# A change to a kernel

A Trainium2 kernel in Tile. Each change is traced through the code before it is run; then its result is given, and at the end why.

## The inputs

From the reference program:

~~~python
D_MODEL = 1024
BATCH = 1
SEQ = 128
DEPTH = 2
DEC_BATCH = 1
DEC_SEQ = 256
PAST_LEN = 128
GRID_W = 64
N_EVEN = (DEPTH + 1) // 2
N_ODD = DEPTH // 2
MLA_HEADS = 8
Q_LORA = 384
KV_LORA = 256
QK_NOPE = 64
QK_ROPE = 32
V_HEAD = 64
CONV_CH = 512
CONV_W = 31
CONV_PAD = CONV_W // 2
GQA_HEADS = 16
GQA_KV_HEADS = 4
GQA_HEAD_DIM = 64
D_FF = 2816
MACARON = 0.5
N_MOD = 9
Q_BLOCK = 128
ROPE_BASE = 10000.0
EPS = 1e-6
IN_A = Q_LORA + KV_LORA + QK_ROPE + 2 * CONV_CH
MIX_A = MLA_HEADS * V_HEAD + CONV_CH
IN_C = (GQA_HEADS + 2 * GQA_KV_HEADS) * GQA_HEAD_DIM
MIX_C = GQA_HEADS * GQA_HEAD_DIM
kernel_name = 'hybrid_mla_conformer_gqa_diffusion_step'
~~~

The reference program's inputs, by name, type and shape:

~~~text
x_prompt: float32 [1, 128, 1024]
x_sample: float32 [1, 256, 1024]
cache_mla_ckv: float32 [1, 1, 128, 256]
cache_mla_krope: float32 [1, 1, 128, 32]
cache_gqa_k: float32 [1, 1, 128, 4, 64]
cache_gqa_v: float32 [1, 1, 128, 4, 64]
c: float32 [1, 1024]
c_ctx: float32 [1024]
g_ff1: float32 [2, 1024]
w_ff1_in: float32 [2, 1024, 5632]
w_ff1_out: float32 [2, 2816, 1024]
g_mix: float32 [2, 1024]
g_ff2: float32 [2, 1024]
w_ff2_in: float32 [2, 1024, 5632]
w_ff2_out: float32 [2, 2816, 1024]
w_mod: float32 [2, 1024, 9216]
b_mod: float32 [2, 9216]
w_in_a: float32 [1, 1024, 1696]
g_q_lora: float32 [1, 384]
w_q_up: float32 [1, 384, 768]
g_kv_lora: float32 [1, 256]
w_kv_up: float32 [1, 256, 1024]
w_dw: float32 [1, 31, 512]
b_dw: float32 [1, 512]
g_conv_ln: float32 [1, 512]
b_conv_ln: float32 [1, 512]
w_out_a: float32 [1, 1024, 1024]
w_in_c: float32 [1, 1024, 1536]
g_q_head: float32 [1, 64]
g_k_head: float32 [1, 64]
w_out_c: float32 [1, 1024, 1024]
g_final: float32 [1024]
~~~

## The kernel

This version passes the check below. Parts that the changes do not touch are left out, as marked.

~~~python
from collections import deque
import concourse.bass as bass
import concourse.tile as tile
from concourse import mybir
F32 = mybir.dt.float32
F32R = mybir.dt.float32r
BF16 = mybir.dt.bfloat16
I32 = mybir.dt.int32
AF = mybir.ActivationFunctionType
ALU = mybir.AluOpType
AX = mybir.AxisListType
PSUM = bass.MemoryType.PSUM
P = 128
D = 1024
ND = D // P
DFF = 2816
NF = DFF // P
NH = NF // 2
T = 384
TL = 256
TC = T - TL
TB = T + 2
UN = 2048
HW = 448
EPS = 1e-6
SEG = ((0, TL, 0), (TL, T, 1))
NRAW, NRAWM = 3, 2
PB = (4, 2, 2)
LEAD = "m0 m1 u00 x0 m2 u10 m3 u20 x1 u01 m4 m5 m6 u11 x2 m7 x3 u21"
DVD = (5,)
WORK = ("e0 m0 c0 m1 k0 i00 g0 q1 l00 e1 k1 q0 g1 a0 e2 c1 h0 a1 m2 z1 h1 j0 e3 i10 j1 f00 k2 l10 c2 g2 m3 c3 a2 f10 "
        "i20 f01 h2 l20 f11 k3 i01 j2 g3 q3 f20 l01 q2 f02 a3 z2 h3 m4 z3 j3 f21 k4 m5 f12 g4 f22 m6 i11 f03 k6 q5 "
        "f13 a4 q4 a5 h4 l11 g6 f23 h5 j4 m7 q7 j5 q6 f04 a6 i21 z4 f14 h6 z5 l21 f05 k7 g7 j6 f24 z6 f15 a7 z7 h7 "
        "f25 j7 r f06 f16 f26 t f07 f17 f27")
F0 = 5
LATE = 400
ORD = (0, 1, 4, 5, 2, 6, 3)
BG1, BG2 = 9, 9
V_GF1, V_GMIX, V_GF2, V_GFIN, V_BMOD, V_C = 0, 16, 32, 48, 56, 200
V_GQL, V_GKVL, V_BDW, V_GLN, V_BLN, V_WDW, V_GQH, V_GKH = 216, 219, 221, 225, 229, 233, 357, 358
NV = 359
K_ID, K_ONE, K_HSEL, K_COL, K_GSUM = 0, 128, 256, 288, 289
NK = 291
SH1, SC1, G1, SHM, SCM, GM, SH2, SC2, G2 = range(9)
SWAP8 = [(i // 16) * 16 + (i % 16 + 8) % 16 for i in range(32)]
SWAP16 = [(i + 16) % 32 for i in range(32)]
def pair_col(i, k):
    return (k // 4 * 8 + i * 4 + k % 4) * P
class Step:
    def __init__(self, ap=None, cols=0, split=True, mm=None, post=None, ring="raw", add=False):
        self.ap, self.cols, self.split, self.mm, self.post, self.ring = ap, cols, split, mm, post, ring
        self.add = add
        self.raw = self.buf = None
        self.parts = []
    def w(self, c, n=P):
        for c0, c1, hi, lo in self.parts:
            if c0 <= c < c1:
                return hi[:, c - c0:c - c0 + n], lo[:, c - c0:c - c0 + n]
class Trunk:
    def __init__(self, nc, tc, a):
        self.nc, self.tc, self.a = nc, tc, a
        self.mods = {}
        self.sq = {}
        self.later = []
        self.mid = []
        self.bg = []
    def run(self):
        nc, tc, a = self.nc, self.tc, self.a
        with tc.tile_pool(name="const", bufs=1) as const, \
                tc.tile_pool(name="raw", bufs=NRAW) as rawp, \
                tc.tile_pool(name="split", bufs=4) as splitp, \
                tc.tile_pool(name="tmp", bufs=2) as tmp, \
                tc.tile_pool(name="pmm", bufs=PB[0], space=PSUM) as pmm, \
                tc.tile_pool(name="ptr", bufs=PB[1], space=PSUM) as ptr, \
                tc.tile_pool(name="pax", bufs=PB[2], space=PSUM) as pax:
            self.const, self.rawp, self.splitp, self.tmp = const, rawp, splitp, tmp
            self.pmm, self.ptr, self.pax = pmm, ptr, pax
            self.body()
    def ps_mm(self):
        return self.pmm.tile([P, 512], F32, tag="mm", name="ps_mm")
    def ps_tr(self):
        return self.ptr.tile([P, 512], F32, tag="tr", name="ps_tr")
    def ps_ax(self):
        return self.pax.tile([P, 512], F32, tag="ax", name="ps_ax")
    def tb(self, tag, cols=T, bufs=None, dt=F32):
        return self.tmp.tile([P, cols], dt, tag=tag, name=tag, bufs=bufs)
    def setup(self):
        nc, a, const = self.nc, self.a, self.const
        c = lambda shape, name, dt=F32: const.tile(shape, dt, tag=name, name=name)
# ... lines 90 to 103 left out
    def pad(self, cols):
        self.nc.gpsimd.memset(self.const.tile([P, cols], F32, tag=f"pad{cols}", name="pad"), 0.0)
    def take_h(self, dt):
        return [self.const.tile([P, ND, HW], dt, tag=n, name=n) for n in ("Hh", "Hl")]
    def load_e(self):
        self.eb = self.ffnp.tile([P, 2, D], F32, tag="eb", name="eb")
        self.nc.sync.dma_start(out=self.eb, in_=self.a["cc"].unsqueeze(0).to_broadcast([P, 2, D]))
        self.nc.scalar.activation(self.eb, self.eb, AF.Silu)
    def v(self, off, n=1):
        return self.vec[:, off:off + n]
    def split_half(self, s, h):
        self.split_hi(s, h)
        self.split_lo(s, h)
    def split_hi(self, s, h):
        half = UN // 2 if s.cols in (UN, UN // 2) else (s.cols // P + 1) // 2 * P
        c0, c1 = ((0, half), (half, s.cols))[h]
        if c0 == c1:
            return
        if s.buf:
            hi, lo = (b[:, c0:c1] for b in s.buf)
        else:
            hi, lo = (self.splitp.tile([P, UN // 2], F32R, tag=t, name="w" + t)[:, :c1 - c0] for t in ("hi", "lo"))
        self.nc.scalar.copy(hi, s.raw[:, c0:c1])
        s.parts.append((c0, c1, hi, lo))
    def split_lo(self, s, h):
        if h == len(s.parts):
            return
        c0, c1, hi, lo = s.parts[h]
        raw = s.raw[:, c0:c1]
        if s.add:
            self.nc.scalar.activation(lo, raw, AF.Copy, scale=-1.0)
            self.nc.gpsimd.dma_start(out=lo.bitcast(F32), in_=raw, accum_op=ALU.add)
        else:
            self.nc.vector.tensor_tensor(out=lo, in0=raw, in1=hi.bitcast(F32), op=ALU.subtract)
    def stream(self, steps):
        depth = {"raw": NRAW, "rawm": NRAWM}
        rest = {r: deque(s for s in steps if s.ap is not None and s.ring == r and s.raw is None)
                for r in depth}
        out = {r: deque() for r in depth}
        def load():
            def one(s):
                if len(out[s.ring]) == depth[s.ring]:
                    return False
                pool = self.rawp if s.ring == "raw" else self.ffnp
                s.raw = pool.tile([P, UN], F32, tag=s.ring, name=s.ring, bufs=depth[s.ring])
                self.nc.sync.dma_start(out=s.raw[:, :s.cols], in_=s.ap)
                out[s.ring].append(s)
                return True
            for r in ("raw", "rawm"):
                if r == "rawm" and i + 4 < mod1:
# ... lines 154 to 156 left out
        i = 0
        mod1 = min([k for k, s in enumerate(steps) if s.ring == "rawm"], default=0)
        load()
        done_split = {id(s) for s in steps if s.parts}
        def split(s):
            for h in range(2):
                self.split_half(s, h)
            done_split.add(id(s))
        consumed = set()
        def retire():
            for q in out.values():
                while q and id(q[0]) in consumed:
                    q.popleft()
            load()
        prev = None
        for i, s in enumerate(steps):
            want = 0
            for x in steps[i:]:
                if x.ap is not None and x.split:
                    if id(x) not in done_split:
                        if x.raw is None:
                            break
                        split(x)
                        consumed.add(id(x))
                        retire()
                    want += 1
                    if want == 2:
                        break
            if prev is not None and prev.post:
                prev.post()
            if s.mm:
                s.mm(s)
            while self.mid:
                self.mid.pop(0)()
            if s.ap is not None and not s.split:
                consumed.add(id(s))
            retire()
# ... lines 194 to 196 left out
            prev = s
        if prev is not None and prev.post:
            prev.post()
        while self.later:
            due, self.later = self.later, []
            for f in due:
                f()
    def pop_mid(self):
        if self.mid:
            self.mid.pop(0)()
    def pop_bg(self, n):
        for _ in range(n):
            self.bg = [q for q in self.bg if q]
            if not self.bg:
                return
            q = self.bg.pop(0)
            q.popleft()()
            self.bg.insert(1, q)
    def mm3(self, out, hi, lo, rh, rl, start, stop):
        mm = self.nc.tensor.matmul
        mm(out, lhsT=lo, rhs=rh, start=start, stop=False)
        mm(out, lhsT=hi, rhs=rl, start=False, stop=False)
        mm(out, lhsT=hi, rhs=rh, start=False, stop=stop)
    def start(self, units):
        nc, tc = self.nc, self.tc
        m = self.const.tile([P, ND, 2, 2], F32, tag="mstart", name="mstart")
        for s, t in zip(units, ("Gh2", "Gl2", "Gh1")):
            s.raw = self.ffnp.tile([P, UN], F32, tag=t, name="first")
        units[2].buf = [self.ffnp.tile([P, UN], F32R, tag=t, name="w" + t) for t in ("Gh3", "Gl3")]
        self.epad = self.ffnp.tile([P, ND, 32], F32, tag="Gl1", name="epad")
# ... lines 227 to 231 left out
        self.eb = self.ffnp.tile([P, 2, D], F32, tag="eb", name="eb")
        def mod_room(d):
            if d in (1, 3, 6):
                return self.ffnp.tile([P, UN], F32, tag="rawm", name="rawm", bufs=NRAWM)
            return self.rawp.tile([P, UN], F32, tag="raw", name="raw", bufs=NRAW)
        def load(o):
            kind, i = o[0], int(o[1])
            if kind == "m":
                raws[i] = mod_room(i)
                nc.sync.dma_start(out=raws[i], in_=self.a["wm0"][i])
            elif kind == "x":
                nc.sync.dma_start(out=self.X[:, 2 * i:2 * i + 2], in_=self.a["x"][:, 2 * i:2 * i + 2])
            else:
                c = int(o[2]) * UN // 2
                nc.sync.dma_start(out=units[i].raw[:, c:c + UN // 2], in_=units[i].ap[:, c:c + UN // 2])
        def quarter(q):
            c, h = q // 2, q % 2
            ps = bank["e", q] = self.ps_tr()
            for j in range(4):
                nc.tensor.matmul(ps[:, j * P:j * P + P], rhs=self.ident, start=True, stop=True,
                                 lhsT=self.epad[:, 4 * h + j, c:c + 1].to_broadcast([P, P]))
        def spread(q):
            c, h = q // 2, q % 2
            (nc.vector.tensor_copy if h else nc.scalar.copy)(self.eb[:, c, 512 * h:512 * h + 512], bank["e", q])
        def mod(d):
            if d in DVD:
                self.rows(raws[d].rearrange("p (v k) -> p v k", v=2), m[:, d])
                return
            ps = bank[d] = self.ps_ax()
            for kk in range(2):
                for j in range(4):
                    k = 2 * j + kk
                    nc.tensor.matmul(ps[32 * j:32 * j + 32, 0:256], lhsT=self.epad[:, k, :],
                                     rhs=raws[d][:, k * 256:k * 256 + 256], start=(kk == 0), stop=(kk == 1),
                                     tile_position=(0, 32 * j))
        def keep(d):
            bank["g", d] = self.tb("g")[:, 0:256]
            nc.scalar.copy(bank["g", d], bank[d][:, 0:256])
        def turn(d):
            ps, sb = bank[d], bank["g", d]
            for h in range(2):
                nc.tensor.matmul(ps[:, 256 + 2 * h:258 + 2 * h], lhsT=sb[:, P * h:P * h + P],
                                 rhs=self.cst[:, K_GSUM:K_GSUM + 2], start=True, stop=True)
        def bias(d):
            src = m[:, d] if d in DVD else bank[d][:, 256:260].rearrange("p (v c) -> p v c", v=2)
            b = self.vec[:, V_BMOD:V_BMOD + 2 * ND].rearrange("p (v d) -> p d v", v=2)[:, d].unsqueeze(2)
            nc.vector.tensor_tensor(out=m[:, d], in0=src, in1=b.to_broadcast([P, 2, 2]), op=ALU.add)
            nc.vector.tensor_scalar(out=m[:, d, SC1], in0=m[:, d, SC1], scalar1=1.0,
                                    scalar2=self.v(V_GF1 + d), op0=ALU.add, op1=ALU.mult)
# ... lines 281 to 291 left out
    def mod_ve_steps(self, l, v):
        nc = self.nc
        st = {}
        def unit(u):
            def go(s):
                if self.eb is None:
                    self.load_e()
                if u == 0:
                    st["m"] = self.const.tile([P, ND, 2], F32, tag=f"mod{l}_{v}", name=f"mod{l}_{v}")
                raw = s.raw.rearrange("p (d k) -> p d k", d=2)
                with self.tc.high_priority(offset=-LATE):
                    self.rows(raw, st["m"][:, 2 * u:2 * u + 2])
            return go
        def post():
            m = st["m"]
            o = V_BMOD + (l * 9 + v) * ND
            nc.vector.tensor_tensor(out=m, in0=m, in1=self.vec[:, o:o + ND].unsqueeze(2).to_broadcast([P, ND, 2]),
                                    op=ALU.add)
            self.mod_finish(l, v, m)
        return [Step(self.a["wmt"][l, v, u], UN, False, unit(u), post if u == 3 else None, "rawm") for u in range(4)]
    def rows(self, raw, out):
        for i in range(2):
            for c in range(2):
                junk = raw[:, i] if c else self.ffnp.tile([P, D], BF16, tag="junk", name="junk")
                self.nc.vector.scalar_tensor_tensor(out=junk, in0=raw[:, i], scalar=1.0, in1=self.eb[:, c],
                                                    op0=ALU.mult, op1=ALU.mult, accum_out=out[:, i, c:c + 1])
    def mod_finish(self, l, v, m):
        nc = self.nc
        if v in (SC1, SCM, SC2):
            g = {SC1: V_GF1, SCM: V_GMIX, SC2: V_GF2}[v] + l * ND
            nc.vector.scalar_tensor_tensor(
                out=m, in0=m, scalar=1.0,
                in1=self.vec[:, g:g + ND].unsqueeze(2).to_broadcast([P, ND, 2]),
                op0=ALU.add, op1=ALU.mult)
        elif v in (G1, G2):
            nc.vector.tensor_scalar(out=m, in0=m, scalar1=0.5, scalar2=None, op0=ALU.mult)
        self.mods[l, v] = m
    def make_h(self, d, sh, gm):
        self.make_hi(d, sh, gm)
        self.make_lo(d, sh, gm)
    def make_hi(self, d, sh, gm):
        nc = self.nc
        nc.scalar.copy(self.Hh[:, d, T:TB], sh)
        for s0, s1, c in SEG:
            nc.scalar.activation(self.Hh[:, d, s0:s1], self.X[:, d, s0:s1], AF.Copy, scale=gm[:, c:c + 1])
    def make_lo(self, d, sh, gm):
        nc = self.nc
        nc.vector.tensor_tensor(out=self.Hl[:, d, T:TB], in0=sh, in1=self.Hh[:, d, T:TB].bitcast(F32),
                                op=ALU.subtract)
        for s0, s1, c in SEG:
            nc.vector.scalar_tensor_tensor(
                out=self.Hl[:, d, s0:s1], in0=self.X[:, d, s0:s1], scalar=gm[:, c:c + 1],
                in1=self.Hh[:, d, s0:s1].bitcast(F32), op0=ALU.mult, op1=ALU.subtract)
    def square(self, d):
        self.square_of(d)
        self.square_add(d)
    def square_of(self, d):
        sq = self.sq[d] = self.ssq if d == 0 else self.tb("sa")
        self.nc.scalar.activation(sq, self.X[:, d, :], AF.Square)
    def square_add(self, d):
        if d:
            self.nc.vector.tensor_tensor(out=self.ssq, in0=self.ssq, in1=self.sq.pop(d), op=ALU.add)
    def sum_rsqrt(self):
        ps = self.ps_ax()
        self.token_sums(ps, self.ssq)
        self.r3 = self.tb("r3", 3)
        self.rsqrt(self.r3, ps[:, 0:3], 1.0 / D)
    def token_sums(self, ps, sq):
        for t in range(3):
            self.nc.tensor.matmul(ps[:, t:t + 1], lhsT=sq[:, t * P:t * P + P], rhs=self.one, start=True, stop=True)
    def sum_spread(self):
        self.spread(self.R, self.r3)
    def sum_r(self, wide):
        if not wide:
            self.sum_rsqrt()
            self.sum_spread()
            return
        ps = self.ps_ax()
        self.nc.tensor.matmul(ps[:, :T], lhsT=self.ones, rhs=self.ssq, start=True, stop=True)
        self.rsqrt(self.R, ps[:, :T], 1.0, self.tb("t2"), self.tb("g"))
    def spread(self, out, r):
        ps = self.ps_ax()
        self.turn_rows(ps, r)
        if out is not None:
            self.nc.scalar.copy(out, ps[:, :T])
        return ps
    def turn_rows(self, ps, r):
        g = r.shape[1] // 3
        n = P // g
        for t in range(3):
            for i in range(g):
                col = r[:, g * t + i:g * t + i + 1].to_broadcast([P, n])
                if g == 1:
                    self.nc.tensor.transpose(ps[:, t * P:t * P + P], col, self.ident)
                else:
                    self.nc.tensor.matmul(ps[n * i:n * i + n, t * P:t * P + P], lhsT=col, rhs=self.ident,
                                          start=True, stop=True, tile_position=(0, n * i))
    def rsqrt(self, out, src, scale, v=None, w=None):
        ve = self.nc.vector
        if v is None:
            v, w = (self.tb(t, 24)[:, :src.shape[1]] for t in ("rsv", "rsw"))
        ve.tensor_scalar(out=v, in0=src, scalar1=scale, scalar2=EPS, op0=ALU.mult, op1=ALU.add)
        ve.tensor_scalar(out=out.bitcast(I32), in0=v.bitcast(I32), scalar1=-0.5, scalar2=float(0x5F3759DF),
                         op0=ALU.mult, op1=ALU.add)
        for _ in range(3):
            ve.tensor_tensor(out=w, in0=out, in1=out, op=ALU.mult)
            ve.scalar_tensor_tensor(out=w, in0=w, scalar=-0.5, in1=v, op0=ALU.mult, op1=ALU.mult)
            ve.scalar_tensor_tensor(out=out, in0=w, scalar=1.5, in1=out, op0=ALU.add, op1=ALU.mult)
    def resid(self, d, ps, gate, nxt):
        nc = self.nc
        for s0, s1, c in SEG:
            nc.vector.scalar_tensor_tensor(
                out=self.X[:, d, s0:s1], in0=ps[:, s0:s1], scalar=gate[:, d, c:c + 1],
                in1=self.X[:, d, s0:s1], op0=ALU.mult, op1=ALU.add)
        if nxt is not None:
            l, sh, sc = nxt
            self.make_h(d, self.mods[l, sh][:, d], self.mods[l, sc][:, d])
        self.square(d)
        if nxt is None:
            if d == 0:
                self.Xg = self.take_h(F32)[0]
            nc.scalar.activation(self.Xg[:, d, :T], self.X[:, d], AF.Copy, scale=self.v(V_GFIN + d))
        elif d == ND - 1:
            self.mid.append(lambda: self.sum_r((l, sh) != (0, SHM)))
    def ffn(self, l, which, fill_in, fill_out, nxt, first=False):
# ... lines 417 to 419 left out
        steps = []
        with self.tc.tile_pool(name=f"ffn{l}{which}", bufs=1, reuse_waits="tile") as fp:
            self.ffnp = fp
            self.eb = None
            G = {}
            def gated(f):
                i = (f + 2) // 6
                if i not in G:
                    G[i] = [fp.tile([P, 6 if i else 4, T], F32R, tag=f"{t}{i}", name=t) for t in ("Gh", "Gl")]
                return [g[:, f - max(0, 6 * i - 2)] for g in G[i]]
            def in_step(f):
                st = {}
                def upto(s, n):
                    if "p" not in st:
                        st["p"] = (self.ps_tr(), self.ps_tr()) if s.buf else (self.ps_mm(), self.ps_mm())
                        st["k"] = 0
                    for k in range(st["k"], n):
                        for i, p in enumerate(st["p"]):
                            self.mm3(p[:, :TB], *s.w(pair_col(i, k)), self.Hh[:, k, :TB], self.Hl[:, k, :TB],
                                     k == 0, k == ND - 1)
                        if k == 4:
                            self.pop_mid()
                    st["k"] = n
                def post():
                    pa, pb = st["p"]
                    ba = self.tb("ba", 2)
                    nc.vector.tensor_copy(ba, pa[:, T:TB])
                    ta = self.tb("ta")
                    nc.vector.tensor_tensor(out=ta, in0=pa[:, :T], in1=self.R, op=ALU.mult)
                    sa = self.tb("sa")
                    for s0, s1, c in SEG:
                        nc.scalar.activation(sa[:, s0:s1], ta[:, s0:s1], AF.Silu, bias=ba[:, c:c + 1])
                    bb = self.tb("bb", 2)
                    nc.vector.tensor_copy(bb, pb[:, T:TB])
                    t2 = self.tb("t2")
                    nc.vector.tensor_tensor(out=t2, in0=pb[:, :T], in1=self.R, op=ALU.mult)
                    g = self.tb("g")
                    for s0, s1, c in SEG:
                        nc.vector.scalar_tensor_tensor(
                            out=g[:, s0:s1], in0=t2[:, s0:s1], scalar=bb[:, c:c + 1], in1=sa[:, s0:s1],
                            op0=ALU.add, op1=ALU.mult)
                    self.split_to(*gated(f), g)
# ... lines 462 to 464 left out
            def out_step(d, h, st):
                def mm(s):
                    if h == 0:
                        st["p"] = self.ps_mm()
                    for k in range(NH):
                        f = h * NH + k
                        self.mm3(st["p"][:, :T], *s.w(k * P), *gated(f), f == 0, f == NF - 1)
                def post():
                    self.resid(d, st["p"], self.mods[gkey], nxt)
                return Step(wo[d, h], NH * P, True, mm, post if h else None)
# ... lines 475 to 497 left out
            self.stream(steps)
    def in_unit(self, ap, posts, get=None, before=None, after=None, add=False):
        st = {}
        def mm(s):
            if before:
                before()
            ps = [(get or self.ps_mm)() for _ in posts]
            st["p"] = ps
            for k in range(ND):
                for i, p in enumerate(ps):
                    self.mm3(p[:, :TB], *s.w(pair_col(i, k)), self.Hh[:, k, :TB], self.Hl[:, k, :TB],
                             k == 0, k == ND - 1)
                if k == 4:
                    self.pop_mid()
            if after:
                after()
        def post():
            for f, p in zip(posts, st["p"]):
                f(p)
        return Step(ap, UN, True, mm, post, add=add)
    def norm_in(self, ps, out):
        nc = self.nc
        b = self.tb("ba", 2)
        nc.vector.tensor_copy(b, ps[:, T:TB])
        t = self.tb("ta")
        nc.vector.tensor_tensor(out=t, in0=ps[:, :T], in1=self.R, op=ALU.mult)
        for s0, s1, c in SEG:
            nc.scalar.activation(out[:, s0:s1], t[:, s0:s1], AF.Identity, bias=b[:, c:c + 1])
    def split_to(self, hi, lo, src):
        self.nc.scalar.copy(hi, src)
        self.nc.vector.tensor_tensor(out=lo, in0=src, in1=hi.bitcast(F32), op=ALU.subtract)
    def rope(self, x, cos, sin, swap, out, tmp):
        nc = self.nc
        t = tmp.tile([P, TL], F32, tag="rp", name="rp", bufs=2)
        nc.vector.stream_shuffle(out=t, in_=x, mask=swap)
        nc.vector.tensor_tensor(out=t, in0=t, in1=sin, op=ALU.mult)
        nc.vector.tensor_tensor(out=out, in0=x, in1=cos, op=ALU.mult)
        nc.vector.tensor_tensor(out=out, in0=out, in1=t, op=ALU.add)
    def attention(self, heads, pairs, pool=None):
        nc = self.nc
        S = {}
        room = []
        copy = nc.vector.tensor_copy if pool else nc.scalar.copy
        def scratch(i, h):
            if pool:
                return pool.tile([P, 7 * P], F32, tag=("pr", "pt")[i], name="pr", bufs=(4, 2)[i])
            if not room:
                room.extend(t.rearrange("p a b -> p (a b)") for t in self.take_h(F32))
            n = 4 + h % 2 if i else h % 4
            return room[n // 3][:, n % 3 * 7 * P:(n % 3 + 1) * 7 * P]
        def scores(hs, part=None):
            if part is None:
                scores(hs, 0)
# ... lines 551 to 597 left out
        def values(hs, MXh, MXl, ps=None):
            q = (ps or self.ps_tr)()
            self.turn_rows(q, Rm.pop(hs[0]))
            R = self.tb("g")
# ... lines 602 to 614 left out
        groups = [list(range(i, i + 2)) for i in range(0, len(heads), 2)]
        def first():
            scores(groups[0])
            softmax(groups[0])
        def ahead(i):
            if i + 1 < len(groups):
                scores(groups[i + 1])
        def group(i, MXh, MXl, ps=None):
            turn(groups[i], ps)
            values(groups[i], MXh, MXl, ps)
            if i + 1 < len(groups):
                softmax(groups[i + 1])
            self.pop_bg(BG2)
        def rest(MXh, MXl, i0=0):
            for i in range(i0, len(groups)):
                ahead(i)
                group(i, MXh, MXl)
        def laid(MXh, MXl, i0, unit):
            with self.tc.manual_schedule(engines={mybir.EngineType.Activation, mybir.EngineType.PE}):
                for i in range(i0, len(groups)):
# ... lines 635 to 637 left out
                    turn(groups[i])
                    for hs in nxt:
                        scores(hs, 1)
                    if nxt:
                        softmax(groups[i + 1])
                    else:
                        self.split_half(unit, 0)
                        self.split_half(unit, 1)
                    values(groups[i], MXh, MXl)
        return first, rest, ahead, group, laid
    def out_steps(self, w, MXh, MXl, gate, nxt):
        steps = []
        def step(u):
            st = {}
            def mm(s):
                get = self.ps_tr if u == 2 else self.ps_mm
                st["p"] = [get(), get()]
                for k in range(ND):
                    for i, p in enumerate(st["p"]):
                        self.mm3(p[:, :T], *s.w(pair_col(i, k)), MXh[:, k], MXl[:, k], k == 0, k == ND - 1)
            def post():
                for i, p in enumerate(st["p"]):
                    self.resid(2 * u + i, p, gate(), nxt)
            return Step(w[u], UN, True, mm, post)
        return [step(u) for u in range(ND // 2)]
    def out_halves(self, w, MXh, MXl, gate, nxt):
        half = UN // 2
        sts = [{} for _ in range(3)]
        def step(u, h):
            st = sts[u]
            def mm(s):
                if h == 0:
                    get = self.ps_tr if u == 2 else self.ps_mm
                    st["p"] = [get(), get()]
                for k in range(4 * h, 4 * h + 4):
                    for i, p in enumerate(st["p"]):
                        self.mm3(p[:, :T], *s.w(pair_col(i, k) - h * half), MXh[:, k], MXl[:, k],
                                 k == 0, k == ND - 1)
            def post():
                for i, p in enumerate(st["p"]):
                    self.resid(2 * u + i, p, gate(), nxt)
            return Step(w[u][:, h * half:h * half + half], half, True, mm, post if h else None, add=True)
        last = self.out_steps(w, MXh, MXl, gate, nxt)[3]
        last.add = True
        return [step(u, 0) for u in range(3)], [step(u, 1) for u in range(3)], last
    def mixer_a(self, l, nxt):
        nc, a, tc = self.nc, self.a, self.tc
        with tc.tile_pool(name="ma", bufs=1, reuse_waits="tile") as mp:
            t1 = lambda shape, name, dt=F32: mp.tile(shape, dt, tag=name, name=name)
            qT = [t1([P, T], f"qT{h}") for h in range(8)]
            kT = [t1([P, 512], f"kT{h}") for h in range(8)]
            Vt = t1([P, 4, 512], "Vt")
            ub = [t1([P, 429], f"ub{j}") for j in range(4)]
            acc = [t1([P, 399], f"acc{j}") for j in range(4)]
            rs, nrs = t1([P, 3], "rs"), t1([P, 3], "nrs")
            with tc.tile_pool(name="map", bufs=1, reuse_waits="tile") as pp:
                t2 = lambda shape, name, dt=F32: pp.tile(shape, dt, tag=name, name=name)
                cqh, cql = t2([P, 3, T], "cqh", F32R), t2([P, 3, T], "cql", F32R)
                cat = t2([P, 2, 512], "cat")
                cath, catl = t2([P, 2, 512], "cath", F32R), t2([P, 2, 512], "catl", F32R)
                krf = t2([P, 512], "krf")
                rope = t2([P, 2, TL], "ropea")
                ropeq = t2([P, 2, T], "ropeaq")
                nc.scalar.dma_start(out=rope, in_=a["ropea"])
                nc.scalar.dma_start(out=ropeq, in_=a["ropeaq"])
                nc.scalar.dma_start(out=cat[:, :, 0:P], in_=a["cckv"])
                nc.scalar.dma_start(out=krf[:, 0:P], in_=a["ckr"])
                for j in range(4):
                    nc.gpsimd.memset(ub[j], 0.0)
                sqs = []
                def square(sums, src):
                    sq = pp.tile([P, T], F32, tag="sqq", name="sqq", bufs=4)
                    nc.scalar.activation(sq, src, AF.Square)
                    if sums:
                        nc.vector.tensor_tensor(out=sums[0], in0=sums[0], in1=sq, op=ALU.add)
                    else:
                        sums.append(sq)
                def p_cq(i):
                    def f(ps):
                        q = self.tb("t2")
                        self.norm_in(ps, q)
                        square(sqs, q)
                        g = self.v(V_GQL + i)
                        nc.scalar.activation(cqh[:, i], q, AF.Copy, scale=g)
                        nc.vector.scalar_tensor_tensor(out=cql[:, i], in0=q, scalar=g, in1=cqh[:, i].bitcast(F32),
                                                       op0=ALU.mult, op1=ALU.subtract)
                        if i == 2:
                            def sums():
                                p = self.ps_ax()
                                self.token_sums(p, sqs[0])
                                self.rsqrt(rs, p[:, 0:3], 1.0 / 384)
                                sc = float(96) ** -0.5
                                nc.vector.tensor_scalar(out=nrs, in0=rs, scalar1=-sc, scalar2=None, op0=ALU.mult)
                                nc.vector.tensor_scalar(out=rs, in0=rs, scalar1=sc, scalar2=None, op0=ALU.mult)
                            self.later.append(sums)
                    return f
                kvs = []
                def p_ckv(i):
                    def f(ps):
                        self.norm_in(ps, cat[:, i, P:512])
                        square(kvs, cat[:, i, P:512])
                        if i == 1:
                            self.later.append(ckv_norm)
                    return f
                def ckv_norm():
                    p = self.ps_ax()
                    self.token_sums(p, kvs[0])
                    rk = self.tb("sa")
                    r = self.tb("r3", 3)
                    self.rsqrt(r, p[:, 0:3], 1.0 / 256)
                    self.spread(rk, r)
                    for i in range(2):
                        nc.vector.scalar_tensor_tensor(out=cat[:, i, P:512], in0=cat[:, i, P:512],
                                                       scalar=self.v(V_GKVL + i), in1=rk, op0=ALU.mult, op1=ALU.mult)
                        nc.scalar.dma_start(out=a["o_ckv"][i], in_=cat[:, i, T:512])
                    self.split_to(cath, catl, cat)
                def p_kr(ps):
                    self.norm_in(ps, krf[:, P:512])
                    nc.scalar.dma_start(out=a["o_kr"], in_=krf[32:64, T:512])
                    self.rope(krf[:, P:T], rope[:, 0], rope[:, 1], SWAP8, krf[:, P:T], pp)
                    for h in range(8):
                        r = slice(64, P) if h % 2 == 0 else slice(0, 64)
                        nc.scalar.copy(kT[h][r, :], krf[r, :])
                def p_ua(j):
                    def f(ps):
                        b = self.tb("ba", 2)
                        nc.vector.tensor_copy(b, ps[:, T:TB])
                        t = self.tb("ta")
                        nc.vector.tensor_tensor(out=t, in0=ps[:, :T], in1=self.R, op=ALU.mult)
                        ua[j] = (t, b)
                    return f
                ua = {}
                def p_ub(j):
                    def f(ps):
                        b = self.tb("bb", 2)
                        nc.vector.tensor_copy(b, ps[:, T:TB])
                        t = self.tb("t2")
                        nc.vector.tensor_tensor(out=t, in0=ps[:, :T], in1=self.R, op=ALU.mult)
                        g = self.tb("sa")
                        for s0, s1, c in SEG:
                            nc.scalar.activation(g[:, s0:s1], t[:, s0:s1], AF.Sigmoid, bias=b[:, c:c + 1])
                        at, ab = ua[j]
                        for (s0, s1, c), o in zip(SEG, (15, 286)):
                            nc.vector.scalar_tensor_tensor(out=ub[j][:, o:o + s1 - s0], in0=at[:, s0:s1],
                                                           scalar=ab[:, c:c + 1], in1=g[:, s0:s1],
                                                           op0=ALU.add, op1=ALU.mult)
                        taps(j)
                    return f
                def taps(j):
                    w = lambda t: self.v(V_WDW + j * 31 + t)
                    src = lambda t: ub[j][:, t:t + 399]
                    def tap(t):
                        if t == 0:
                            nc.vector.tensor_scalar(out=acc[j], in0=src(t), scalar1=w(t), scalar2=self.v(V_BDW + j),
                                                    op0=ALU.mult, op1=ALU.add)
                        else:
                            nc.vector.scalar_tensor_tensor(out=acc[j], in0=src(t), scalar=w(t), in1=acc[j],
                                                           op0=ALU.mult, op1=ALU.add)
                    self.bg.append(deque(lambda t=t: tap(t) for t in range(31)))
                def q_step(u):
                    def mm(s):
                        for h in range(4):
                            p = (self.ps_tr if u else self.ps_mm)()
                            for k in range(3):
                                self.mm3(p[:, :T], *s.w((3 * h + k) * P), cqh[:, k], cql[:, k], k == 0, k == 2)
                            nc.vector.tensor_tensor(out=qT[4 * u + h], in0=p[:, :T], in1=ropeq[:, h % 2], op=ALU.mult)
                    return Step(a["wqu"][u], 1536, True, mm, add=True)
                def kv_step():
                    st = {}
                    def mm(s):
                        for pr in range(4):
                            p = self.ps_mm()
                            for k in range(2):
                                self.mm3(p, *s.w(k * 1024 + pr * P), cath[:, k], catl[:, k], k == 0, k == 1)
                            nc.scalar.copy(kT[2 * pr][0:64, :], p[0:64, :])
                            nc.scalar.copy(kT[2 * pr + 1][64:P, :], p[64:P, :])
                        first()
                        for kt in range(4):
                            p = self.ps_tr()
                            c = slice(kt * P, kt * P + P)
                            for k in range(2):
                                self.mm3(p, cath[:, k, c], catl[:, k, c], *s.w(k * 1024 + 512, 512),
                                         k == 0, k == 1)
                            nc.scalar.copy(Vt[:, kt], p)
                    return Step(a["wkvu"], UN, True, mm, add=True)
                heads = []
                for h in range(8):
                    V = lambda kt, h=h: Vt[:, kt, 64 * h:64 * h + 64]
                    heads.append((qT[h], kT[h], slice(0, P), V, rs, nrs, h // 2, h % 2))
                first, rest, _, _, _ = self.attention(heads, False)
                w = a["wia"]
                def bg(s):
                    post = s.post
                    def f():
                        if post:
                            post()
                        self.pop_bg(BG1)
                    s.post = f
                    return s
                steps = [self.in_unit(w[j], [p_ua(j), p_ub(j)], add=True) for j in range(4)]
                steps += [self.in_unit(w[4], [p_ckv(0), p_ckv(1)], add=True),
                          self.in_unit(w[5], [p_kr, p_cq(0)], add=True),
                          self.in_unit(w[6], [p_cq(1), p_cq(2)], add=True)]
                steps = [steps[i] for i in ORD]
                steps += [q_step(0), kv_step(), q_step(1)]
                self.stream([bg(s) for s in steps])
            with tc.tile_pool(name="maa", bufs=1, reuse_waits="tile") as ap:
                MXh = ap.tile([P, 8, T], F32R, tag="MXh", name="MXh")
                MXl = ap.tile([P, 8, T], F32R, tag="MXl", name="MXl")
                rest(MXh, MXl)
                self.Hh, self.Hl = self.take_h(F32R)
                self.pop_bg(1000)
                ln = [Step(mm=lambda s, f=f: f()) for f in self.conv_ln(ub, acc, MXh, MXl)]
                first, second, last = self.out_halves(a["woa"], MXh, MXl, lambda: self.mods[l, GM], nxt)
                self.stream([x for p in zip(first, ln) for x in p] + second + [last])
    def conv_ln(self, ub, acc, MXh, MXl):
        nc = self.nc
        cols = ((0, TL), (271, 399))
        sq, st = [], {}
        def centre():
            p = self.ps_ax()
            for o, (c0, c1) in ((0, cols[0]), (TL, cols[1])):
                for j in range(4):
                    nc.tensor.matmul(p[:, o:o + c1 - c0], lhsT=self.ones, rhs=acc[j][:, c0:c1],
                                     start=(j == 0), stop=(j == 3))
            for j in range(4):
                for o, (c0, c1) in ((0, cols[0]), (TL, cols[1])):
                    nc.vector.scalar_tensor_tensor(out=acc[j][:, c0:c1], in0=p[:, o:o + c1 - c0], scalar=-2.0,
                                                   in1=acc[j][:, c0:c1], op0=ALU.mult, op1=ALU.add)
                s = ub[j][:, 0:399]
                nc.scalar.activation(s, acc[j], AF.Square)
                sq.append(s)
                if j % 2:
                    nc.vector.tensor_tensor(out=sq[j - 1], in0=sq[j - 1], in1=s, op=ALU.add)
        def scale():
            p = self.ps_ax()
            for t, c in enumerate((0, P, 271)):
                for j in (0, 2):
                    nc.tensor.matmul(p[:, t:t + 1], lhsT=sq[j][:, c:c + P], rhs=self.one, start=(j == 0), stop=(j == 2))
            r3 = st["r"] = self.tb("r3", 3)
            self.rsqrt(r3, p[:, 0:3], 1.0 / 512)
            nc.scalar.activation(self.tb("ba", 2), r3[:, 0:2], AF.Silu)
        def finish():
            r = self.spread(None, st["r"])
            for j in range(4):
                n = self.tb("ta")
                for o, (c0, c1) in ((0, cols[0]), (TL, cols[1])):
                    nc.vector.tensor_tensor(out=n[:, o:o + c1 - c0], in0=acc[j][:, c0:c1], in1=r[:, o:o + c1 - c0],
                                            op=ALU.mult)
                g = self.tb("g")
                nc.scalar.activation(g, n, AF.Silu, scale=self.v(V_GLN + j), bias=self.v(V_BLN + j))
                self.split_to(MXh[:, 4 + j], MXl[:, 4 + j], g)
        return centre, scale, finish
    def mixer_c(self, l, nxt):
        nc, a, tc = self.nc, self.a, self.tc
        with tc.tile_pool(name="mc", bufs=1, reuse_waits="tile") as mp:
            t1 = lambda shape, name, dt=F32: mp.tile(shape, dt, tag=name, name=name)
            MXh, MXl = t1([P, 8, T], "MXh", F32R), t1([P, 8, T], "MXl", F32R)
            qT = [t1([P, T], f"qT{h}") for h in range(8)]
            kT = [t1([P, 512], f"kT{h}") for h in range(2)]
            Vt = t1([P, 4, 256], "Vt")
            sc = [t1([P, 24], f"sc{i}") for i in range(2)]
# ... lines 900 to 905 left out
            for i in range(2):
                nc.scalar.dma_start(out=kT[i][:, 0:P], in_=a["cgk"][i])
            nc.scalar.dma_start(out=Vt[:, 0, :], in_=a["cgv"])
            nc.vector.stream_shuffle(out=gsw, in_=gq, mask=SWAP16)
# ... lines 910 to 912 left out
            def head_sums(sqs):
                p = self.ps_ax()
                for i, sq in enumerate(sqs):
                    for t in range(3):
                        nc.tensor.matmul(p[:, 6 * i + 2 * t:6 * i + 2 * t + 2], lhsT=sq[:, t * P:t * P + P],
                                         rhs=self.hsel, start=True, stop=True)
                r = mp.tile([P, 12], F32, tag="r12", name="r12", bufs=2)
                self.rsqrt(r, p[:, 0:12], 1.0 / 64)
                return r
            def head_sums4(sqs):
# ... lines 923 to 931 left out
                r = mp.tile([P, 24], F32, tag="r24", name="r24", bufs=1)
# ... lines 933 to 936 left out
            def p_k(i):
                def f(ps):
                    kb = mp.tile([P, T], F32, tag="kb", name="kb", bufs=2)
                    self.norm_in(ps, kb)
                    sq = mp.tile([P, T], F32, tag="sqk", name="sqk", bufs=2)
                    nc.scalar.activation(sq, kb, AF.Square)
                    kq.append((kb, sq))
                    if i == 1:
                        self.later.append(norm)
                return f
            def norm():
                r = head_sums([sq for _, sq in kq])
                for i, (kb, _) in enumerate(kq):
                    rk = mp.tile([P, T], F32, tag="rk", name="rk", bufs=1)
                    self.spread(rk, r[:, 6 * i:6 * i + 6])
                    nc.vector.scalar_tensor_tensor(out=kT[i][:, P:512], in0=kb, scalar=self.v(V_GKH), in1=rk,
                                                   op0=ALU.mult, op1=ALU.mult)
                    nc.scalar.dma_start(out=a["o_gk"][i], in_=kT[i][:, T:512])
                    self.rope(kT[i][:, P:T], rope[:, 0], rope[:, 1], SWAP16, kT[i][:, P:T], mp)
            def p_v(i):
                def f(ps):
                    vb = mp.tile([P, T], F32, tag="vb", name="vb", bufs=2)
                    self.norm_in(ps, vb)
                    nc.scalar.dma_start(out=a["o_gv"][i], in_=vb[:, TL:T])
                    def tr():
                        p = self.ps_tr()
                        for t in range(3):
                            nc.tensor.transpose(p[:, t * P:t * P + P], vb[:, t * P:t * P + P], self.ident)
                        nc.vector.tensor_copy(Vt[:, 1:4, i * P:i * P + P],
                                              p[:, 0:T].rearrange("p (a b) -> p a b", b=P))
                    self.later.append(tr)
                return f
            qq = []
            def p_q(i):
                def f(ps):
                    qb = mp.tile([P, T], F32, tag="qb", name="qb", bufs=2)
                    self.norm_in(ps, qb)
                    sq = mp.tile([P, T], F32, tag="sqq", name="sqq", bufs=4)
                    nc.scalar.activation(sq, qb, AF.Square)
                    self.rope(qb[:, :TL], ropeq[:, 0], ropeq[:, 1], SWAP16, qT[i][:, :TL], mp)
                    nc.scalar.activation(qT[i][:, TL:T], qb[:, TL:T], AF.Copy, scale=gq)
                    qq.append(sq)
                    if i % 4 == 3:
                        four = qq[-4:]
                        def sums():
                            r = head_sums4(four)
                            nc.vector.tensor_scalar(out=sc[i // 4], in0=r, scalar1=0.125, scalar2=None, op0=ALU.mult)
                            nc.vector.tensor_scalar(out=nsc[i // 4], in0=r, scalar1=-0.125, scalar2=None, op0=ALU.mult)
                        (self.mid if i == 3 else self.later).append(sums)
# ... lines 986 to 988 left out
            for i in range(8):
                for h in range(2):
                    kv = 2 * (i % 2) + h
                    V = lambda kt, kv=kv: Vt[:, kt, 64 * kv:64 * kv + 64]
# ... lines 993 to 1003 left out
            outs[0].raw = self.rawp.tile([P, UN], F32, tag="raw", name="raw", bufs=NRAW)
# ... lines 1005 to 1007 left out
    def body(self):
        nc, a = self.nc, self.a
        self.setup()
        W = lambda l, *vs: [s for v in vs for s in self.mod_ve_steps(l, v)]
        self.ffn(0, 0, W(0, G1, SCM, SHM), W(0, GM, SC2, SH2), (0, SHM, SCM), True)
        self.mixer_a(0, (0, SH2, SC2))
        self.ffn(0, 1, W(0, G2) + W(1, SC1, SH1), W(1, G1, SCM, SHM), (1, SH1, SC1))
        self.ffn(1, 0, W(1, GM), W(1, SC2, SH2), (1, SHM, SCM))
        self.mixer_c(1, (1, SH2, SC2))
        self.ffn(1, 1, W(1, G2), [], None)
        self.sum_rsqrt()
        self.store()
    def store(self):
# ... lines 1021 to 1028 left out
        for h in range(2):
            for t in range(3):
                y = self.splitp.tile([P, UN // 2], F32R, tag=("hi", "lo")[(h + t) % 2], name="y")[:, :512].bitcast(F32)
# ... lines 1032 to 1036 left out
_OUTS = {"y": (3, P, D), "o_ckv": (2, P, TC), "o_kr": (32, TC), "o_gk": (2, P, TC), "o_gv": (2, P, TC)}
def _rope_tables(np, dim, n=TL, width=64):
    half = dim // 2
    q = half // 2
    inv = np.float32(10000.0) ** (-np.arange(0, half, 2, dtype=np.float32) / np.float32(half))
    pos = (np.repeat(np.arange(n // width), width), np.tile(np.arange(width), n // width))
    cos, sin = np.zeros((dim, n), np.float32), np.zeros((dim, n), np.float32)
    for r in range(dim):
        ang = pos[r // half].astype(np.float32) * inv[r % q].astype(np.float32)
        cos[r] = np.cos(ang)
        sin[r] = np.sin(ang) * (-1 if r % half < q else 1)
    return cos, sin
# ... lines 1049 to 1099 left out
    tiles = lambda w: f(w.reshape(-1, P, w.shape[1] // P, P).transpose(2, 1, 0, 3))
# ... lines 1101 to 1117 left out
    out["woa"] = pair(tiles(i["w_out_a"][0]))
# ... lines 1119 to 1128 left out
def kernel(**inputs):
# ... lines 1130 to 1134 left out
    aps = {k: nc.dram_tensor(k, v.shape, F32, kind="ExternalInput").ap() for k, v in arrays.items()}
    for k, s in _OUTS.items():
        aps[k] = nc.dram_tensor(k, s, F32, kind="ExternalOutput").ap()
# ... lines 1138 to 1147 left out
~~~

## The check

Each version is built for the chip and then run in the instruction-level simulator with its race detector on. The run must end, and the outputs must be finite and agree with the reference within bounds. A version can fail by a data race, a semaphore race, a deadlock, NaN or inf, wrong values, a read of memory that it has not written, or a refusal by the build. The simulator fills memory that was never written with NaN and refuses most reads of bytes that still belong to an earlier tile. Tile gives a tile its slot at its first write; tiles of one tag take their slots in the order in which the code first writes them, while other ready work may be reordered; a deadlock over slots is found when the kernel is built.

## Change 1, to the kernel above

~~~diff
--- before.py
+++ after.py
@@ -36,6 +36,7 @@
 LATE = 400
 ORD = (0, 1, 4, 5, 2, 6, 3)
 BG1, BG2 = 9, 9
+AHEAD = (4, 4, 4, 3, 2, 3, 2, 1, 2, 1)
 V_GF1, V_GMIX, V_GF2, V_GFIN, V_BMOD, V_C = 0, 16, 32, 48, 56, 200
 V_GQL, V_GKVL, V_BDW, V_GLN, V_BLN, V_WDW, V_GQH, V_GKH = 216, 219, 221, 225, 229, 233, 357, 358
 NV = 359
@@ -135,7 +136,7 @@
             self.nc.gpsimd.dma_start(out=lo.bitcast(F32), in_=raw, accum_op=ALU.add)
         else:
             self.nc.vector.tensor_tensor(out=lo, in0=raw, in1=hi.bitcast(F32), op=ALU.subtract)
-    def stream(self, steps):
+    def stream(self, steps, ahead=None):
         depth = {"raw": NRAW, "rawm": NRAWM}
         rest = {r: deque(s for s in steps if s.ap is not None and s.ring == r and s.raw is None)
                 for r in depth}
@@ -180,7 +181,7 @@
                         consumed.add(id(x))
                         retire()
                     want += 1
-                    if want == 2:
+                    if want == (ahead[i] if ahead else 2):
                         break
             if prev is not None and prev.post:
                 prev.post()
@@ -660,26 +661,28 @@
                     self.resid(2 * u + i, p, gate(), nxt)
             return Step(w[u], UN, True, mm, post)
         return [step(u) for u in range(ND // 2)]
-    def out_halves(self, w, MXh, MXl, gate, nxt):
+    def out_halves(self, w, MXh, MXl, gate, nxt, amid):
         half = UN // 2
-        sts = [{} for _ in range(3)]
+        sts = [{"p": {}} for _ in range(4)]
+        def part(u, h, tiles):
+            st = sts[u]
+            for k in range(4 * h, 4 * h + 4):
+                for i in tiles:
+                    if i not in st["p"]:
+                        st["p"][i] = ((self.ps_ax, self.ps_mm)[i] if u == 3 else self.ps_tr if u == 2 else self.ps_mm)()
+                    hi, lo = st[h].w(pair_col(i, k) - h * half)
+                    self.mm3(st["p"][i][:, :T], hi, lo, MXh[:, k], MXl[:, k], k == 0, k == ND - 1)
+                    amid.get((u, h, 2 * (k % 4) + i), lambda: None)()
         def step(u, h):
-            st = sts[u]
             def mm(s):
-                if h == 0:
-                    get = self.ps_tr if u == 2 else self.ps_mm
-                    st["p"] = [get(), get()]
-                for k in range(4 * h, 4 * h + 4):
-                    for i, p in enumerate(st["p"]):
-                        self.mm3(p[:, :T], *s.w(pair_col(i, k) - h * half), MXh[:, k], MXl[:, k],
-                                 k == 0, k == ND - 1)
+                part(u, h, (0,) if (u, h) == (3, 0) else (0, 1))
             def post():
-                for i, p in enumerate(st["p"]):
-                    self.resid(2 * u + i, p, gate(), nxt)
-            return Step(w[u][:, h * half:h * half + half], half, True, mm, post if h else None, add=True)
-        last = self.out_steps(w, MXh, MXl, gate, nxt)[3]
-        last.add = True
-        return [step(u, 0) for u in range(3)], [step(u, 1) for u in range(3)], last
+                for i in range(2):
+                    self.resid(2 * u + i, sts[u]["p"][i], gate(), nxt)
+            s = sts[u][h] = Step(w[u][:, h * half:h * half + half], half, True, mm, post if h else None, add=(u, h) != (3, 1))
+            return s
+        first, second = ([step(u, h) for u in range(4)] for h in range(2))
+        return first, second[:2] + [Step(mm=lambda s: part(3, 0, (1,)))] + second[2:]
     def mixer_a(self, l, nxt):
         nc, a, tc = self.nc, self.a, self.tc
         with tc.tile_pool(name="ma", bufs=1, reuse_waits="tile") as mp:
@@ -755,9 +758,10 @@
                     self.norm_in(ps, krf[:, P:512])
                     nc.scalar.dma_start(out=a["o_kr"], in_=krf[32:64, T:512])
                     self.rope(krf[:, P:T], rope[:, 0], rope[:, 1], SWAP8, krf[:, P:T], pp)
-                    for h in range(8):
-                        r = slice(64, P) if h % 2 == 0 else slice(0, 64)
-                        nc.scalar.copy(kT[h][r, :], krf[r, :])
+                    with tc.high_priority(offset=-LATE):
+                        for h in range(8):
+                            r = slice(64, P) if h % 2 == 0 else slice(0, 64)
+                            nc.scalar.copy(kT[h][r, :], krf[r, :])
                 def p_ua(j):
                     def f(ps):
                         b = self.tb("ba", 2)
@@ -847,9 +851,11 @@
                 rest(MXh, MXl)
                 self.Hh, self.Hl = self.take_h(F32R)
                 self.pop_bg(1000)
-                ln = [Step(mm=lambda s, f=f: f()) for f in self.conv_ln(ub, acc, MXh, MXl)]
-                first, second, last = self.out_halves(a["woa"], MXh, MXl, lambda: self.mods[l, GM], nxt)
-                self.stream([x for p in zip(first, ln) for x in p] + second + [last])
+                centre, scale, spread, finish = self.conv_ln(ub, acc, MXh, MXl)
+                first, second = self.out_halves(a["woa"], MXh, MXl, lambda: self.mods[l, GM], nxt,
+                                                {(1, 0, 1): centre, (2, 0, 3): scale, (3, 0, 0): spread})
+                with tc.manual_schedule(engines={mybir.EngineType.Activation, mybir.EngineType.PE}):
+                    self.stream(first + [Step(mm=lambda s: finish())] + second, AHEAD)
     def conv_ln(self, ub, acc, MXh, MXl):
         nc = self.nc
         cols = ((0, TL), (271, 399))
@@ -869,16 +875,18 @@
                 sq.append(s)
                 if j % 2:
                     nc.vector.tensor_tensor(out=sq[j - 1], in0=sq[j - 1], in1=s, op=ALU.add)
+            nc.scalar.activation(self.tb("ba", 2), sq[3][:, 0:2], AF.Silu)
         def scale():
-            p = self.ps_ax()
+            p = st["p"] = self.ps_ax()
             for t, c in enumerate((0, P, 271)):
                 for j in (0, 2):
                     nc.tensor.matmul(p[:, t:t + 1], lhsT=sq[j][:, c:c + P], rhs=self.one, start=(j == 0), stop=(j == 2))
             r3 = st["r"] = self.tb("r3", 3)
             self.rsqrt(r3, p[:, 0:3], 1.0 / 512)
-            nc.scalar.activation(self.tb("ba", 2), r3[:, 0:2], AF.Silu)
+        def spread():
+            self.turn_rows(st["p"], st["r"])
         def finish():
-            r = self.spread(None, st["r"])
+            r = st["p"]
             for j in range(4):
                 n = self.tb("ta")
                 for o, (c0, c1) in ((0, cols[0]), (TL, cols[1])):
@@ -887,7 +895,7 @@
                 g = self.tb("g")
                 nc.scalar.activation(g, n, AF.Silu, scale=self.v(V_GLN + j), bias=self.v(V_BLN + j))
                 self.split_to(MXh[:, 4 + j], MXl[:, 4 + j], g)
-        return centre, scale, finish
+        return centre, scale, spread, finish
     def mixer_c(self, l, nxt):
         nc, a, tc = self.nc, self.a, self.tc
         with tc.tile_pool(name="mc", bufs=1, reuse_waits="tile") as mp:
~~~

### Trace

1. The diff, hunk by hunk.
 - `AHEAD`: ten integers.
 - `stream(self, steps, ahead=None)`: the look-ahead limit becomes `ahead[i] if ahead else 2`. It touches tags `raw` (3 slots) and `hi`/`lo` (4 slots each).
 - `out_halves`: unit 3 is also cut in halves. PSUM tiles become a dict `st["p"]`, unit 3 takes one `ax` and one `mm` bank, and `amid` callbacks run between matmuls.
 - `p_kr`: eight `kT` copies move under `high_priority(offset=-LATE)`.
 - `mixer_a` tail: four conv_ln pieces, `manual_schedule` over Activation and PE, and a new step list.
 - `conv_ln`: the Silu warm-up moves to `centre`; `spread` writes the bank that `scale` used.

2. Step list and `AHEAD`. `first` holds u0h0, u1h0, u2h0, u3h0 (i=0..3), then finish (4). `second[:2]` is u0h1, u1h1 (5, 6), then the matmul-only step (7), then u2h1, u3h1 (8, 9). That is ten steps for ten entries, so `ahead[i]` stays in range. Other callers pass nothing and keep 2.

3. Do four splits ahead exceed the four `hi`/`lo` slots? Each half has 1024 columns, so `half = UN // 2` gives (0,1024), then (1024,1024), which returns: one `hi` and one `lo` tile per step.
 - i=0, want 4: u0h0, u1h0, u2h0, u3h0 fill four slots.
 - i=1, want 4: u1h0, u2h0, u3h0 count, u0h1 is the fifth tile. Its ACT copy waits for u0h0's readers, the PE work of step 0, already traced.
 - i=2, want 4: u2h0, u3h0, u0h1, then u1h1, which needs u1h0's slot, read in step 1.
 - i=3, want 3, and i=4, want 2: nothing new.
 - i=5, want 3: u0h1, u1h1, then u2h1 in u2h0's slot. u3h0 stays alive for step 7; live tiles are four.
 - i=6 and 7: nothing new.
 - i=8, want 2: u2h1, then u3h1; u0h1, u1h1 and u3h0 have all been read by step 7.
 Every new tile waits only on PE work earlier in code order, so no slot is held by a later step.

4. Is `x.raw` loaded when wanted at i=0? Three loads go out, and u3h0 is fourth. After each `split(x)`, `consumed.add(id(x))` and `retire()` pop the front and call `load()`, so u3h0 is loaded after the first split. If a raw were missing, `break` would leave a step unsplit, but all eight halves go through FIFO in the same order as the splits. The part of `load` that is left out (154 to 156) and lines 194 to 196 are unseen. Each raw slot frees on its ACT reads and its accumulating DMA, or on the DVE subtract for u3h1.

5. Indexing. `pair_col(i,k) - h * half`: for h=0, k=0..3 gives 0..384 for i=0 and 512..896 for i=1. For h=1, k=4 gives 1024−1024=0, and k=7, i=1 gives (8+4+3)·128−1024=896. All lie in 0..1024. `sts[u][h] = Step(...)` is set when the step is built, before `part` reads `st[h]`.

6. Callback keys `2 * (k % 4) + i`: (1,0,1) fires after k=0, i=1; (2,0,3) after k=1, i=1; (3,0,0) after k=0, i=0. Step 7 runs u=3, h=0 with i=1 only, making keys (3,0,1), (3,0,3) and so on, so `spread` does not fire twice. Each fires once, in the order centre, scale, spread, finish.

7. PSUM banks. u0 and u1 take four `mm`, u2 takes two `tr`. `ax`: centre is first, scale second, u3's tile 0 third. The third waits until centre's `p` is done with, that is until the DVE −2.0 operations read it; those precede `scale`. Step 7 asks for a fifth `mm`: u0's posts ran at i=6 (prev is u0h1), so resid(0) and resid(1) are traced and free their banks. They need PE step 5 only. No PE instruction waits on a later one.

8. Does an interleaved `start=True` destroy an open group? The Trainium skill's PSUM page says the first flag clears a whole 2 KiB bank over the written quadrants. The callbacks write only their own `ax` tiles, each a full [P,512] F32 bank, and open groups sit in other banks. `spread` transposes into `st["p"]`, over the three sums that `rsqrt` read; Tile orders that write after the read of the same tile. u3's accumulation runs k=0 start to k=7 stop for each tile: tile 0 in steps 3 and 9, tile 1 in 7 and 9.

9. Can the fixed ACT and PE orders form a cycle? ACT: four splits; the u0h1 split (waits PE step 0); centre's squares and Silu (wait PE centre, then DVE); the u1h1 split (waits end of PE step 1). PE step 1 after centre needs only u1h0 and MX rows. PE scale in step 2 waits for the squares, which precede the u1h1 split on ACT and wait on nothing beyond PE centre. PE spread waits for DVE `rsqrt`. Finish's ACT work waits on DVE, which waits on spread in step 3. ACT's u2h1 split waits on PE step 2. PE step 5 waits for finish's `MXh`/`MXl`. ACT in resid(0), resid(1) waits on PE step 5; resid(2), resid(3) on PE step 6. Both come before ACT's u3h1 copy, and PE needs that copy only in step 9. No edge points backwards in code order.

10. Tmp tags with two slots. `g` and `ta` are used four times in finish: the third `g` waits for ACT's copy and DVE's subtract of the first, neither depending on later ACT work. `ba` in centre is never read; its input `sq[3][:, 0:2]` is `ub[3]` after Square, written. `sa` squares are written in d order. All wait only on earlier work.

11. Values: does a k=4..7 matmul precede `finish`? Steps 0..3 and step 7 use k=0..3, written by `rest`. h=1 steps come after step 4. `finish` reads `st["p"]`, now holding the spread rows with the same (o, width) slices. Posts run u0, u1, u2, u3, so `square(0)` starts `ssq` first and d=7 appends the sum last, as resid requires.

12. The `lo` path for u3h1: `add=(u, h) != (3, 1)` is false, so a DVE subtract of raw and hi, both SBUF, gives raw−hi. With add, −raw rounded plus raw gives the same residual. Both forms exist already and are legal.

13. `p_kr` copies: lowering their priority leaves trace-time dependencies in place. `krf` is read after `rope` and the cache DMA, and scores read `kT` after both halves are written. The copies hold no slot that other ready ACT work needs; when nothing else is ready they run. `first` in `mixer_a` is rebound only after `kv_step` has run inside the earlier stream.

14. Forecast. No fault survives. The riskiest access is u3h0's split tile, read as late as step 7 while `hi`/`lo` slots rotate; the count at i=5 (u3h0, u0h1, u1h1, u2h1) closes it at exactly four. Remaining doubt lies in the unprinted lines of `stream` and in the builder's handling of the manual region. A pass is expected.

Verdict before the run: it passes the check (chance of passing: 84 in 100).

### Result

The version passed the check. It also gave the right result on a Trainium2 chip.

## Why change 1 passed

A near version deadlocked:

~~~text
DeadlockException: Deadlock detected!
Tile whi_4511 (needed by I-4513, InstTensorCopy from kernel.py::126) is waiting for a slot of tag 'hi' of pool 'split' (bufs=4); all of that tag's slots are held by whi_4347, whi_4380, whi_4438, whi_4490.
Tile ta_4530 (needed by I-4531, InstTensorTensor from kernel.py::892) is waiting for a slot of tag 'ta' (without tag= or offset=, a tile's tag is its name) of pool 'tmp' (bufs=2); all of that tag's slots are held by ta_4516, ta_4523.
[cut]
~~~

From that version to this one:

~~~diff
--- before.py
+++ after.py
@@ -37,4 +37,5 @@
 ORD = (0, 1, 4, 5, 2, 6, 3)
 BG1, BG2 = 9, 9
+AHEAD = (4, 4, 4, 3, 2, 3, 2, 1, 2, 1)
 V_GF1, V_GMIX, V_GF2, V_GFIN, V_BMOD, V_C = 0, 16, 32, 48, 56, 200
 V_GQL, V_GKVL, V_BDW, V_GLN, V_BLN, V_WDW, V_GQH, V_GKH = 216, 219, 221, 225, 229, 233, 357, 358
@@ -136,5 +137,5 @@
         else:
             self.nc.vector.tensor_tensor(out=lo, in0=raw, in1=hi.bitcast(F32), op=ALU.subtract)
-    def stream(self, steps, ahead=2):
+    def stream(self, steps, ahead=None):
         depth = {"raw": NRAW, "rawm": NRAWM}
         rest = {r: deque(s for s in steps if s.ap is not None and s.ring == r and s.raw is None)
@@ -181,5 +182,5 @@
                         retire()
                     want += 1
-                    if want == ahead:
+                    if want == (ahead[i] if ahead else 2):
                         break
             if prev is not None and prev.post:
@@ -679,5 +680,5 @@
                 for i in range(2):
                     self.resid(2 * u + i, sts[u]["p"][i], gate(), nxt)
-            s = sts[u][h] = Step(w[u][:, h * half:h * half + half], half, True, mm, post if h else None, add=True)
+            s = sts[u][h] = Step(w[u][:, h * half:h * half + half], half, True, mm, post if h else None, add=(u, h) != (3, 1))
             return s
         first, second = ([step(u, h) for u in range(4)] for h in range(2))
@@ -855,5 +856,5 @@
                                                 {(1, 0, 1): centre, (2, 0, 3): scale, (3, 0, 0): spread})
                 with tc.manual_schedule(engines={mybir.EngineType.Activation, mybir.EngineType.PE}):
-                    self.stream(first + [Step(mm=lambda s: finish())] + second, 4)
+                    self.stream(first + [Step(mm=lambda s: finish())] + second, AHEAD)
     def conv_ln(self, ub, acc, MXh, MXl):
         nc = self.nc
~~~

The tightest place is the finish step, i=4. Its ACT copies write the `MXh` rows for k=4..7 and its DVE subtracts, which read those copies, write the `MXl` rows; every second half needs both. ACT and PE run in code order under `manual_schedule`, so a split copy coded before `finish` must not need a slot that only PE work after `finish` frees.

`AHEAD[4]` is 2 and `AHEAD[3]` is 3. At both steps the wanted halves are already split. u2h1 is split at i=5 and u3h1 at i=8, after u0h1's reads in step 5.

The near version used 4 throughout. At i=3 it split u2h1, and at i=4 it wanted u3h1, the fifth live tile. The four slots are then held, likely by u3h0 (read again in step 7), u0h1, u1h1 and u2h1. This fits `whi_4511` waiting on four holders of `hi`.

That ACT copy stands before `finish`'s Silus. `ta_4516` and `ta_4523` are therefore not released, and the third one, `ta_4530`, waits. PE step 5 waits for `finish`, so no `hi` slot frees.

The cycle rule follows from the code order, the four slots and the message. The changed `add=` on u3h1 is not needed to explain it.

The trace in hindsight. The forecast was right, for the real reason. Steps 3 and 9 decided it: step 3 counted four live tiles and no new split at i=3 and i=4, and step 9 placed the u3h1 copy after the resids and found no backward edge. Recounted, both hold.

Step 9 has one false phrase: the squares "wait on nothing beyond PE centre". They also wait for DVE's `scalar_tensor_tensor` on `acc[j]`, as the same step said earlier; no cycle follows.

Step 14 named i=5 as the tight count. The near run shows i=4 to be the place where one more split deadlocks.

Steps 4 and 11 leaned on partly left-out lines of `load` and `values`. The pass settles the doubt over those lines of `stream` and the manual region for this version.

To carry over. When look-ahead splits are placed inside a fixed ACT and PE order, count the live slot holders at each step and check that no split coded before a producing step needs a slot that only that step's consumers free.
